# A change to a kernel

A Trainium2 kernel in Tile. Each change is traced through the code before it is run; then its result is given, and at the end why.

## The inputs

From the reference program:

~~~python
D_MODEL = 2048
BATCH = 1
SEQ = 512
DEPTH = 1
D_MIX = D_MODEL
D_RWKV = D_MIX // 2
RWKV_HEAD = 64
RWKV_HEADS = D_RWKV // RWKV_HEAD
D_POOL = D_MIX - D_RWKV
POOL_WINDOWS = (2, 4, 8, 16)
N_POOL_GROUPS = len(POOL_WINDOWS)
POOL_GROUP = D_POOL // N_POOL_GROUPS
DECAY_LORA = max(32, int(round(1.8 * D_RWKV ** 0.5 / 32)) * 32)
AAA_LORA = max(32, int(round(1.8 * D_RWKV ** 0.5 / 32)) * 32)
GATE_LORA = max(32, int(round(0.6 * D_RWKV ** 0.8 / 32)) * 32)
RWKV_SPLITS = (D_RWKV, 2 * D_RWKV, 3 * D_RWKV, 3 * D_RWKV + DECAY_LORA, 3 * D_RWKV + DECAY_LORA + AAA_LORA)
N_RWKV_COLS = 3 * D_RWKV + DECAY_LORA + AAA_LORA + GATE_LORA
D_IN = N_RWKV_COLS + D_POOL
D_FF = ((8 * D_MODEL // 3 + 255) // 256) * 256
CONV_WIDTH = 3
N_MOD = 6
RMS_EPS = 1e-6
GN_EPS = 64e-5
L2_EPS = 1e-12
kernel_name = 'hymba_rwkv7_pool_convffn_adaln'
_drawn_inputs = setup_inputs
def setup_inputs(seed: int = 0) -> dict:
    key = jax.random.key(seed)
    ks = jax.random.split(key, 27)
    L = DEPTH
    def nrm(k, shape, scale):
        return jax.random.normal(k, shape, jnp.float32) * scale
    ratio = jnp.arange(D_RWKV, dtype=jnp.float32) / (D_RWKV - 1)
    w0 = (-7.0 + 5.0 * ratio ** 0.85 + 0.5)[None, :] + nrm(ks[5], (L, D_RWKV), 0.1)
    return {
        'x': nrm(ks[0], (BATCH, SEQ, D_MODEL), 1.0),
        'c': nrm(ks[1], (BATCH, D_MODEL), 1.0),
        'w_ada': nrm(ks[2], (L, D_MODEL, N_MOD * D_MODEL), D_MODEL ** -0.5),
        'b_ada': nrm(ks[3], (L, N_MOD * D_MODEL), 0.01),
        'norm1_g': 1.0 + nrm(ks[4], (L, D_MODEL), 0.05),
        'w_in': nrm(ks[6], (L, D_MODEL, D_IN), D_MODEL ** -0.5),
        'mu_shift': jax.random.uniform(ks[7], (L, N_RWKV_COLS), jnp.float32),
        'w0': w0,
        'w2': nrm(ks[8], (L, DECAY_LORA, D_RWKV), 0.5 * DECAY_LORA ** -0.5),
        'a0': nrm(ks[9], (L, D_RWKV), 0.1),
        'a2': nrm(ks[10], (L, AAA_LORA, D_RWKV), AAA_LORA ** -0.5),
        'g2': nrm(ks[11], (L, GATE_LORA, D_RWKV), GATE_LORA ** -0.5),
        'k_k': 0.85 + nrm(ks[12], (L, D_RWKV), 0.05),
        'k_a': 1.0 + nrm(ks[13], (L, D_RWKV), 0.05),
        'r_k': nrm(ks[14], (L, RWKV_HEADS, RWKV_HEAD), 0.1),
        'ln_x_w': 1.0 + nrm(ks[15], (L, D_RWKV), 0.05),
        'ln_x_b': nrm(ks[16], (L, D_RWKV), 0.01),
        'pool_w': nrm(ks[17], (L, N_POOL_GROUPS, POOL_GROUP, POOL_GROUP), POOL_GROUP ** -0.5),
        'pool_b': nrm(ks[18], (L, N_POOL_GROUPS, POOL_GROUP), 0.01),
        'pool_scale': 1.0 + nrm(ks[19], (L, D_POOL), 0.05),
        'w_out': nrm(ks[20], (L, D_MIX, D_MODEL), D_MIX ** -0.5),
        'norm2_g': 1.0 + nrm(ks[21], (L, D_MODEL), 0.05),
        'w_up': nrm(ks[22], (L, D_MODEL, 2 * D_FF), D_MODEL ** -0.5),
        'conv_w': nrm(ks[23], (L, CONV_WIDTH, 2 * D_FF), CONV_WIDTH ** -0.5),
        'conv_b': nrm(ks[24], (L, 2 * D_FF), 0.01),
        'w_down': nrm(ks[25], (L, D_FF, D_MODEL), D_FF ** -0.5),
        'norm_f_g': 1.0 + nrm(ks[26], (D_MODEL,), 0.05),
    }
def setup_inputs(seed=0):
    import zlib
    import numpy as np
    out = dict(_drawn_inputs(seed))
    spreads = {}
    factors = {'b_ada': 3.512,
     'w2': 2.745,
     'a0': 5.366,
     'ln_x_w': 4.883,
     'ln_x_b': 46.041,
     'pool_b': 8.0,
     'pool_scale': 2.686,
     'conv_b': 8.0}
    for name, (base, spread) in spreads.items():
        noise = np.random.default_rng([zlib.crc32(name.encode()), seed]).standard_normal(out[name].shape)
        drawn = base * np.exp(spread * noise) if base else spread * noise
        out[name] = jnp.asarray(drawn.astype(out[name].dtype))
    for name, factor in factors.items():
        out[name] = (out[name] * factor).astype(out[name].dtype)
    return out
~~~

## The kernel

This version passes the check below. Parts that the changes do not touch are left out, as marked.

~~~python
from contextlib import ExitStack
import numpy as np
import concourse.bass as bass
import concourse.tile as tile
from concourse import mybir
from concourse._compat import with_exitstack
F32 = mybir.dt.float32
F32R = mybir.dt.float32r
BF16 = mybir.dt.bfloat16
AF = mybir.ActivationFunctionType
ALU = mybir.AluOpType
PSUM = bass.MemoryType.PSUM
P = 128
T = 512
D = 2048
KT = D // P
NF = 44
NP = 8
NC = 4
L = 64
NL = T // L
WC = 512
# ... lines 23 to 32 left out
Q = float(np.exp(-0.5))
# ... lines 34 to 36 left out
for _name, _w in (
    ("b_ada", 96), ("n1", 16), ("n2", 16), ("nf", 16), ("mu", 27), ("w0", 8), ("a0", 8),
# ... lines 39 to 45 left out
for _p in range(1, NP):
# ... lines 47 to 50 left out
def block_kernel(ctx, tc, a, out, stop=None, dbg=None):
    nc = tc.nc
    V, S, G, PE = nc.vector, nc.scalar, nc.gpsimd, nc.tensor
    cp = ctx.enter_context(tc.tile_pool(name="const", bufs=1))
    hctx = ExitStack()
    tp = hctx.enter_context(tc.tile_pool(name="tables", bufs=1, side="right"))
    wp = hctx.enter_context(tc.tile_pool(name="wts", bufs=2, side="right"))
    actp = hctx.enter_context(tc.tile_pool(name="act", bufs=1, side="right"))
# ... lines 59 to 62 left out
    hmat = tp.tile([P, 3, P], F32, tag="hmat", name="hmat")
    nc.sync.dma_start(hmat, a["cmat"][:, 2:5, :])
    ident, ones = (cmat[:, i, :] for i in range(2))
# ... lines 66 to 73 stand in the diff
    lanei = tp.tile([64, 16, 16], F32, tag="lanei", name="lanei")
    nc.sync.dma_start(lanei, a["lanei"][:, :, :])
    prec = tp.tile([P, 16], F32, tag="prec", name="prec")
# ... lines 77 to 79 left out
    def cols(name, lo, hi):
        return vec[:, COLS[name] + lo : COLS[name] + hi]
    eps = cp.tile([P, 3], F32, tag="eps", name="eps")
    nc.gpsimd.memset(eps[:, 0:1], 1e-6)
    nc.gpsimd.memset(eps[:, 1:2], 64e-5)
    nc.gpsimd.memset(eps[:, 2:3], 0.0)
    drv = cp.tile([P, 27 + 8 + 8], F32, tag="drv", name="drv")
    V.tensor_scalar(drv[:, 0:27], cols("mu", 0, 27), -1.0, 1.0, op0=ALU.mult, op1=ALU.add)
# ... lines 88 to 90 left out
    gsc1 = cp.tile([P, KT], F32, tag="gsc1", name="gsc1")
    gsc2 = cp.tile([P, KT], F32, tag="gsc2", name="gsc2")
    b1p = cp.tile([P, KT], F32, tag="b1p", name="b1p")
    V.tensor_scalar_add(b1p, cols("b_ada", 16, 32), 1.0)
    def load_weights(src):
        raw = wp.tile([P, WC], F32, tag="wraw", name="wraw", bufs=4)
        nc.sync.dma_start(raw, src)
        return raw
    def split_weights(raw, eng=V):
        hi = wp.tile([P, WC], F32R, tag="whi", name="whi", bufs=3)
        S.copy(hi, raw)
        lo = wp.tile([P, WC], F32R, tag="wlo", name="wlo", bufs=3)
        eng.tensor_tensor(lo, raw, hi[:, :].bitcast(F32), op=ALU.subtract)
        return hi, lo
    def mm3(ps, wh, wl, xh, xl, start, stop, more=False):
        PE.matmul(ps, wh, xh, start=start, stop=False, skip_group_check=more)
        PE.matmul(ps, wh, xl, start=False, stop=False, skip_group_check=more)
        return PE.matmul(ps, wl, xh, start=False, stop=stop, skip_group_check=more)
    def project(ps, src, acts, start=True, stop=True, engs=(V,)):
        n = len(acts)
        for k0 in range(0, n, WC // P):
            wh, wl = split_weights(load_weights(src[:, k0 * P : k0 * P + WC]), engs[k0 // 4 % len(engs)])
            for kk in range(WC // P):
                k = k0 + kk
                sl = slice(kk * P, (kk + 1) * P)
# ... lines 116 to 120 left out
    def split_act(k, src):
        hi, lo = slots(k)
# ... lines 123 to 126 left out
        V.scalar_tensor_tensor(tmp, x, scale, rstd, op0=ALU.mult, op1=ALU.mult)
        S.activation(hi, tmp, AF.Identity, bias=bias)
        V.scalar_tensor_tensor(lo, tmp, bias, hi.bitcast(F32), op0=ALU.add, op1=ALU.subtract)
    def rms_stats(ps, acts, start=True, stop=True):
# ... lines 131 to 144 left out
    mixd = [tc.dram_tile([P, T], F32, name=f"mixd{i}") for i in range(16)]
# ... lines 146 to 151 left out
    if True:
# ... lines 153 to 162 left out
        with tc.tile_pool(name="ps00", bufs=1, space=PSUM) as ps00:
            pst = ps00.tile([P, NC], F32, tag="st", name="pst")
            acc = p0.tile([P, T], F32, tag="sacc", name="sacc")
            for k in range(KT):
                if k == 0:
                    S.activation(acc, xs[k], AF.Square)
                    continue
                sq = p0.tile([P, T], F32, tag="sq", name="sq", bufs=2)
                S.activation(sq, xs[k], AF.Square)
# ... lines 172 to 174 left out
            rms_bcast(psb, rms_rows(p0, pst, NC), NC)
            S.copy(rstd, psb)
        psctx = ExitStack()
        psa = psctx.enter_context(tc.tile_pool(name="psa", bufs=1, space=PSUM))
        pf = [psa.tile([P, T], F32, tag=t, name="pf") for t in ("mm0", "mm1", "pa0", "pa1")]
        for t in ("pb", "py"):
# ... lines 181 to 183 left out
        for k in range(KT):
            for part in (1, 0):
                j = part * 16 + k
                wa = p0.tile([P, D], F32, tag="wa", name="wa", bufs=4)
                nc.sync.dma_start(wa, a["ada1"][j, :, :])
                jk = p0.tile([P, D], BF16, tag="jk", name="jk", bufs=1)
# ... lines 190 to 194 left out
            h = p0.tile([P, T], F32, tag="h", name="h", bufs=2)
            hi, lo = slots(k)
            modulate(hi[:, :], lo[:, :], h, xs[k], rstd, gsc1[:, k : k + 1], mod[:, k : k + 1])
            H.append((hi, lo))
            for i0 in range(0, 8, WC // P):
                wh, wl = split_weights(load_weights(a["win0"][k, :, i0 * P : i0 * P + WC]))
                for ii in range(WC // P):
                    sl = slice(ii * P, (ii + 1) * P)
                    mm3(pf[i0 + ii], wh[:, sl], wl[:, sl], *H[k], start=k == 0, stop=k == KT - 1)
# ... lines 204 to 206 left out
    actx = ExitStack()
    ra = actx.enter_context(tc.tile_pool(name="ra", bufs=1))
    LAT = {"P": 0.3, "V": 0.2, "S": 0.2, "Q": 0.0}
# ... lines 210 to 215 stand in the diff
        def when(self, t, n=1):
            def fn():
                f = sorted(self.free.values())
                return max(t() if callable(t) else t, f[n - 1]) if len(f) >= n else None
            return fn
# ... lines 221 to 224 left out
        def give(self, tag, t):
            self.free[tag] = t
    mm, pa = Banks(("mm0", "mm1")), Banks(("pa0", "pa1"))
    class Pair:
        pass
    qs = [Pair() for p in range(NP)]
    chains = []
    free_at = {"P": 0.0, "V": 0.0, "S": 0.0, "Q": 0.0}
    def spawn(prio, gen):
        chains.append([prio, gen, next(gen)])
    def run():
        while chains:
            best = {}
            for c in chains:
                eng, busy, after = c[2]
# ... lines 240 to 242 left out
                t = max(t, free_at.get(eng, 0.0))
                best.setdefault(eng, []).append((t, c[0]() if callable(c[0]) else c[0], busy, c))
            pick = None
            for eng, ops in best.items():
# ... lines 247 to 253 left out
            eng = c[2][0]
            if eng in free_at:
                free_at[eng] = t + busy
# ... lines 257 to 265 left out
    def r8(t):
        return t[:, 0:512].rearrange("p (s j) -> p s j", s=8)
    def jl(j):
        return slice(j * L, (j + 1) * L)
    def rktile(name):
        return ra.tile([P, T], F32, tag="rk", name=name, bufs=3)
    def vtile(name):
        return ra.tile([P, T], F32, tag="v", name=name, bufs=2)
    def rpad(name):
        return ra.tile([P, 16 + T], F32, tag="rpad", name=name, bufs=4)
    def shift1(ps, m, dst):
        S.activation(dst, ps, AF.Copy, scale=drv[:, m : m + 1])
    def shift2(ps, m, dst):
        V.scalar_tensor_tensor(dst[:, 1:T], ps[:, 0 : T - 1], col("mu", m), dst[:, 1:T], op0=ALU.mult, op1=ALU.add)
    sg = ra.tile([P, NL, L + 1], F32, tag="sg", name="sg")
    fdecs = [ra.tile([P, NL, 1], F32, tag=f"fdec{i}", name="fdec") for i in range(2)]
    gd = ra.tile([P, NL, P], F32, tag="gd", name="gd")
    xwa, xg1, xg2 = (ra.tile([P, T], F32, tag=n, name=n) for n in ("xwa", "xg1", "xg2"))
    modq = ra.tile([P, NA, 48], F32, tag="modq", name="modq")
    def load_lw(p):
        qs[p].lw = ra.tile([P, P], F32, tag="lw", name="lw")
        nc.sync.dma_start(qs[p].lw, a["lora"][p, :, 0, :])
    def load_pw(gi):
        t = ra.tile([P, T], F32, tag="post", name="pw") if gi == 3 else rktile("pw")
# ... lines 290 to 292 left out
    def opening():
        pf0 = [PF0 - 0.69 * (7 - i) for i in range(8)]
        up = [None, None]
        for i, (m, dst) in enumerate(((24, xwa), (25, xg1), (26, xg2), (0, None), (8, None), (16, None))):
# ... lines 297 to 302 left out
            if i < 4:
                (mm if i < 2 else pa).give(("mm0", "mm1", "pa0", "pa1")[i], t)
# ... lines 305 to 315 left out
        for i in range(2):
            up[i] = rpad("upad")
            V.memset(up[i][:, 0:16], 0.0)
            t = yield "S", 0.5, pf0[6 + i]
# ... lines 320 to 326 stand in the diff
        return (0, 2.5, 4)[min(2, max(0, wnext[0] - cur[0]))]
    def weights():
        land = {0: 0.5, 1: 1.0}
        for i in range(4 * NTILE):
            wnext[0] = i
            if i + 2 < 4 * NTILE and i + 2 not in land:
# ... lines 333 to 339 stand in the diff
            t = yield "V", 0.63, t
            lo = wp.tile([P, WC], F32R, tag="wlo", name="wlo", bufs=3)
            V.tensor_tensor(lo, raw, hi[:, :].bitcast(F32), op=ALU.subtract)
            wsplits.append((hi, lo))
            tblock[i] = t
    def projection():
        for ti in range(NTILE):
            if ti % 3 == 2 and ti < 21:
                load_lw(ti // 3 + 1)
                qs[ti // 3 + 1].tlw = free_at["P"] + 5.0
            for b in range(4):
                for kk in range(4):
                    k = 4 * b + kk
                    for i in range(3):
                        first = k == 0 and i == 0
                        blk = lambda n=4 * ti + b: tblock.get(n)
                        t = yield "P", 0.229, ((lambda blk=blk: None if blk() is None else mm.when(blk())())
                                               if first else blk)
                        if first:
                            ps, tag = mm.take()
                        if kk == 0 and i == 0:
                            wh, wl = wsplits.pop(0)
                        sl = slice(kk * P, (kk + 1) * P)
# ... lines 363 to 368 stand in the diff
    def evict(ti, ps, tag, t):
        if ti < 21:
            p, i = ti // 3 + 1, ti % 3
# ... lines 372 to 377 left out
            mm.give(tag, t)
            if i == 0:
                q.rk = []
            if i < 2:
                q.rk.append((dst, t))
            else:
                q.v, q.made = (dst, t), t
        else:
# ... lines 386 to 390 left out
            S.copy(u[:, 16:], ps)
            mm.give(tag, t)
            if i == 0:
                upads[gi] = [load_pw(gi), u]
            elif gi:
                spawn(5, pool_group(gi, upads[gi][0], [upads[gi][1], u], t))
            else:
                upads[gi].append(u)
    def pool_front(gi, upad, t):
        win = WINS[gi]
        zs = []
        for i in range(2):
            cur_, lo, step = upad[i], 1, 1
            while step < win:
                t = yield "V", 0.64, t
                nxt = rpad("sw")
                V.tensor_add(nxt[:, lo:], cur_[:, lo:], cur_[:, lo - step : 16 + T - step])
                cur_ = nxt
                step *= 2
                lo += step
            z = upad[i][:, 16:]
            t = yield "V", 1.0, t
            edge = ra.tile([P, 16], F32, tag="edge", name="edge")
            V.tensor_mul(edge[:, 0:win], cur_[:, 16 : 16 + win], prec[:, 0:win])
            V.tensor_sub(edge[:, 0:win], edge[:, 0:win], z[:, 0:win])
            V.scalar_tensor_tensor(z, cur_[:, 16:], 1.0 / win, z, op0=ALU.mult, op1=ALU.subtract)
            V.tensor_copy(z[:, 0:win], edge[:, 0:win])
            zs.append(z)
# ... lines 419 to 425 stand in the diff
            j = gi * 2 + d
            mx = rpad("mxp")[:, 16:]
            t2 = yield "S", 0.68, t1
            S.activation(mx, ps, AF.Identity, bias=drv[:, 35 + j : 36 + j], scale=col("psc", j))
            pa.give(tag, t2)
            if gi:
                yield "Q", 0.35, t2
                nc.sync.dma_start(mixd[8 + j], mx)
            else:
                last_mix.append(split_act(14 + d, mx))
# ... lines 436 to 441 left out
    def load_cq(kq):
        t = ra.tile([P, AT], F32, tag="cq", name="cq")
        nc.sync.dma_start(t, cact[0:1, kq * AT : (kq + 1) * AT].partition_broadcast(P))
        cqs.append(t)
    def load_ada(n):
        t = ra.tile([P, AT], F32, tag="war", name="war", bufs=WARB)
        nc.sync.dma_start(t, a["ada2"][n // 48, n % 48, :, :])
        was.append(t)
    def ada_rows():
# ... lines 451 to 455 left out
        land = {}
        for n in range(WARB - 1):
            t = yield "Q", 0.35, 0.0
            load_ada(n)
            land[n] = t + 5.0
        for n in range(n_all):
            kq, j = divmod(n, 48)
            t = yield "V", ADAB, max(land[n], tcq, 3.0 + n * step)
# ... lines 464 to 469 left out
            if n + WARB - 1 < n_all:
                tq = yield "Q", 0.35, 0.0
                load_ada(n + WARB - 1)
                land[n + WARB - 1] = tq + 4.5
    def stage_a(p, q):
        yield "-", 0.0, have(q, "made")
        (r, tr), (k, tk), (v, tv) = q.rk[0], q.rk[1], q.v
        lw = q.lw
        sq = ra.tile([P, T], F32, tag="sq", name="sq")
# ... lines 479 to 485 stand in the diff
        PE.matmul(psal, lw[64:128, :], xwa[64:128, :], start=True, stop=True)
        t = yield "S", 1.85, t
        S.activation(sg[:, :, 1 : L + 1], ch(psw), AF.Sigmoid, bias=col("w0", p))
        pa.give(tagw, t)
        al = q.al = ra.tile([P, T], F32, tag="al", name="al")
        ta = yield "S", 0.6, t
        S.activation(al, psal, AF.Sigmoid, bias=col("a0", p))
        pa.give(taga, ta)
        if p == 0:
            yield "S", 1.2, ta
            for xg in (xg1, xg2):
# ... lines 497 to 499 left out
        cs = ra.tile([P, NL, L + 1], F32, tag="cs", name="cs")
# ... lines 501 to 503 left out
        mid = ra.tile([P, NL, 1], F32, tag="mid", name="mid")
        t = yield "V", 0.9, t
        V.tensor_copy(mid, cs[:, :, L // 2 : L // 2 + 1])
        V.tensor_sub(cs, cs, mid[:, :, :].to_broadcast([P, NL, L + 1]))
        ep = ra.tile([P, NL, L + 1], F32, tag="ep", name="ep")
        te = yield "S", 0.6, t
        S.activation(ep, cs, AF.Exp, scale=-Q)
# ... lines 511 to 517 stand in the diff
        t = yield "V", 0.65, t
        V.tensor_scalar_max(inv, psn, 1e-24)
        pa.give(tag, t)
        t = yield "S", 0.6, t
        S.activation(inv, inv, AF.Ln)
        t = yield "S", 0.6, t
        S.activation(inv, inv, AF.Exp, scale=-0.5)
        fdec = q.fdec = fdecs[p % 2]
        yield "V", 0.16, max(te, tm)
        V.tensor_mul(fdec[:, 0 : NL - 1, :], ep[:, 0 : NL - 1, L : L + 1], em[:, 1:NL, 0:1])
        t = yield "V", 0.68, t
        V.scalar_tensor_tensor(inv, k, col("kk", p), inv, op0=ALU.mult, op1=ALU.mult)
        bt = q.bt = ra.tile([P, T], F32, tag="bt", name="bt", bufs=2)
        t2 = yield "V", 0.63, t
        V.tensor_mul(bt, inv, al)
        t2 = yield "V", 0.63, max(t2, tm)
        V.tensor_mul(ch(bt), ch(bt), em[:, :, 1 : L + 1])
        spawn(3, stage_k(p, q, t2))
        if p > 1:
            tl = yield "-", 0.0, have(qs[p - 2], "left")
            t = max(t, tl)
        ar = q.ar = ra.tile([P, 2, NL, L], F32, tag="ar", name="ar", bufs=2)
        yield "V", 0.63, max(te, t)
        V.scalar_tensor_tensor(ar[:, 0, :, :], ch(inv), -1.0, ep[:, :, 0:L], op0=ALU.mult, op1=ALU.mult)
        t = yield "V", 0.63, max(te, t)
        V.tensor_mul(ar[:, 1, :, :], ch(r), ep[:, :, 1 : L + 1])
# ... lines 544 to 550 stand in the diff
            tn = yield "V", 0.63, t
            V.tensor_mul(sb[:, 4 * h : 4 * h + 4, 0:2, :], pss[h][0][:, :].rearrange("p (c i t) -> p c i t", c=NC, i=2),
# ... lines 553 to 559 stand in the diff
            tn = yield "Q", 0.33, tn
            nc.sync.dma_start(dn[8 * b : 8 * b + 8, :, :].rearrange("s i j -> i s j"),
                              nt[16 * b : 16 * b + 16, :, 16 * (b % 4) : 16 * (b % 4) + 16])
        nl = ra.tile([64, 16, 16], F32, tag="nl", name="nl")
# ... lines 564 to 570 stand in the diff
            n = 15 - s
            t = yield "V", 0.36, t
            pv = prod[:, 0 : s * n].rearrange("p (j t) -> p j t", j=s)
            yv = xyl[:, 1, 0:s, s + 1 : 16]
            V.tensor_tensor(pv, xyl[:, 1, 0:s, s : s + 1].to_broadcast([64, s, n]),
                            nl[:, s : s + 1, s + 1 : 16].to_broadcast([64, s, n]), op=ALU.mult)
            V.tensor_add(yv, yv, pv)
# ... lines 578 to 580 left out
        dx = tc.dram_tile([64, 2, 16, 16], F32, name=f"dx{p}")
        t = yield "Q", 0.35, t
        nc.sync.dma_start(dx[:, :, :, :], xyl)
# ... lines 584 to 592 stand in the diff
        t = yield "S", 0.72, t
        S.activation(al, al, AF.Identity, bias=drv[:, 27 + p : 28 + p], scale=col("ka", p))
        t = yield "V", 0.63, t
        V.tensor_mul(k, k, al)
        kt = q.kt = ra.tile([P, T], F32, tag="kt", name="kt", bufs=2)
        t1 = yield "V", 0.63, t
        V.tensor_mul(ch(kt), ch(k), em[:, :, 1 : L + 1])
# ... lines 600 to 606 stand in the diff
        t = yield "V", 0.63, t
        V.tensor_mul(bv, psb, v)
        pa.give(tag, t)
    def scores(banks, keys, ar):
        for c, e, h, j, s in items:
            PE.matmul(banks[h][HS[e], c * 2 * L : (c + 1) * 2 * L], keys[HS[h], jl(j)], ar[HS[h], :, j, :],
# ... lines 613 to 615 left out
    def btile(tag="pb"):
        return psa.tile([P, 2, T], F32, tag=tag, name=tag)
    def stage_b(p, q):
        yield "-", 0.0, lambda: max(q.tkt, q.ar_made) if hasattr(q, "tkt") and hasattr(q, "ar_made") else None
        sb, ar, bt, kt, fdec = q.sb, q.ar, q.bt, q.kt, q.fdec
        v = q.v[0]
        nt = sb[:, :, 0, :]
# ... lines 623 to 629 stand in the diff
        V.tensor_mul(sk, pk[:, :, :].rearrange("p h (c i t) -> p (h c) i t", c=NC, i=2),
                     masks[:, None, :, :].to_broadcast([P, 8, 2, L]))
        tpb = tsk
        for n in range(4):
            src = (lambda c: v[:, c * P : (c + 1) * P],
                   lambda c: ar[:, 0, 2 * c : 2 * c + 2, :].rearrange("p e t -> p (e t)"),
# ... lines 636 to 645 stand in the diff
        if p:
            yield "-", 0.0, have(qs[p - 1], "done")
# ... lines 648 to 654 stand in the diff
        tlv = yield "S", 0.52, t
        S.copy(rw[:, :, 1, :], r8(pl))
        pa.give(tagl, tlv)
        py = btile("py")
        more = {"start": False, "skip_group_check": True}
        yield "P", 0.6, max(tt, tpy)
# ... lines 661 to 702 stand in the diff
                      stop=True)
        ts = []
        for h, eng in enumerate("SV"):
            ts.append((yield eng, (0.55, 0.63)[h], t))
            (S.copy, V.tensor_copy)[h](rw[:, 4 * h : 4 * h + 4, :, :],
                                       pt[:, h, :].rearrange("p (s i d) -> p s i d", s=4, i=2))
        t = yield "P", 1.05, max(ts)
        pg = btile()
        for c, e, h, j, s in items:
            PE.matmul(pg[HS[h], e, c * 2 * L : (c + 1) * 2 * L], rw[HS[e], s, 0, :], sb[HS[e], s, 1:3, :], start=True,
                      stop=True)
# ... lines 714 to 720 stand in the diff
        for h in range(2):
            tg = yield "V", 0.63, t
            V.tensor_tensor(gd[HS[h], :, HS[h]].rearrange("p (c e) k -> p e c k", e=2), zg[HS[h], :, :, 1, :],
                            ident[HS[h], None, None, HS[h]].to_broadcast([64, 2, NC, L]), op=ALU.add)
        hs = rw[:, :, 0, :]
        hi = slice(NC * L, 2 * NC * L)
        t = yield "V", 0.63, t2
        V.tensor_tensor(hs.rearrange("p (c e) d -> p e c d", e=2),
                        py[:, :, 0 : NC * L].rearrange("p e (c d) -> p e c d", c=NC),
                        fdec[:, :, :].rearrange("p (c e) o -> p e c o", e=2).to_broadcast([P, 2, NC, L]), op=ALU.mult)
        zq = ar[:, 1, :, :].rearrange("p (c e) t -> p e c t", e=2)
        tz = yield "V", 0.63, t2
        V.tensor_tensor(zq, zq, zg[:, :, :, 0, :], op=ALU.add)
# ... lines 734 to 784 stand in the diff
    def all_b():
        for p in range(NP):
            yield from stage_b(p, qs[p])
# ... lines 788 to 792 left out
    qs[0].tlw = 5.0
    pw3 = load_pw(3)
    mm.free.clear()
    pa.free.clear()
    free_at["P"] = PF0
    with tc.manual_schedule():
        for prio, gen in ((0, opening()), (1, all_b()), (2, all_a()), (weights_prio, weights()), (6, projection()), (7, ada_rows())):
            spawn(prio, gen)
# ... lines 801 to 806 left out
    def load_mix(i):
        t = wp.tile([P, WC], F32, tag="wraw", name="mxl", bufs=4)
        nc.sync.dma_start(t, mixd[MIX_ORDER[i]])
        M.append(split_act(i, t))
    def out_block(f, k0):
        return project(pss[f], a["wout"][f, :, k0 * P : (k0 + 4) * P], M[k0 : k0 + 4], start=k0 == 0, stop=k0 == KT - 4)
# ... lines 813 to 822 left out
    pb, py = btile(), btile("py")
    pss = [pb[:, 0, :], pb[:, 1, :], py[:, 0, :], py[:, 1, :]]
# ... lines 825 to 835 left out
    rb = ctx.enter_context(tc.tile_pool(name="rb", bufs=1, reuse_waits="tile"))
    psm = ctx.enter_context(tc.tile_pool(name="psm", bufs=8, space=PSUM, reuse_waits="tile"))
    HT = T // 2
    H0, H1 = slice(0, HT), slice(HT, T)
    QW = 4 * P
# ... lines 841 to 867 left out
        V.scalar_tensor_tensor(x, ps, gate, x, op0=ALU.mult, op1=ALU.add)
# ... lines 869 to 894 left out
        ps = bank()[:, 0:HT]
# ... lines 896 to 928 left out
    ea = ctx.enter_context(tc.tile_pool(name="ea", bufs=1, reuse_waits="tile"))
# ... lines 930 to 932 left out
    ub = ctx.enter_context(tc.tile_pool(name="ub", bufs=1, side="right", reuse_waits="tile"))
# ... lines 934 to 943 left out
    def wsplit(src):
# ... lines 945 to 947 left out
        hi = pool.tile([P, 2 * QW], F32R, tag="whi" + tag, name="uhi")
        S.copy(hi[:, 0:n], src)
        lo = pool.tile([P, 2 * QW], F32R, tag="wlo" + tag, name="ulo")
        lo_of[0] = V.tensor_tensor(lo[:, 0:n], src, hi[:, 0:n].bitcast(F32), op=ALU.subtract)
        return hi, lo
    def product(ps, w, Y, start=True):
# ... lines 954 to 969 left out
        ps = bank()[:, 0:HT]
        product(ps, w[:, W1], Y11)
        S.copy(s_[:, H1], ps)
        ps = bank()[:, 0:HT]
# ... lines 974 to 978 left out
    def combos():
        for g in range(2):
# ... lines 981 to 990 left out
            t2 = wide("t2")
# ... lines 992 to 1020 left out
        S.activation(y, u, AF.Identity, bias=cb, scale=c2)
# ... lines 1022 to 1047 left out
    A = []
# ... lines 1049 to 1063 left out
    for n, j in enumerate(order):
# ... lines 1065 to 1074 left out
        pa = bank()[:, 0:HT]
# ... lines 1076 to 1098 left out
        product(pa, r2, T2, start=j < NB)
# ... lines 1100 to 1126 left out
        V.scalar_tensor_tensor(jk, wa, 1.0, cb, op0=ALU.mult, op1=ALU.mult, accum_out=mod[:, 80 + i : 81 + i])
# ... lines 1128 to 1136 left out
    def down(ps, f, h, acts, blocks=(0, 8, 16)):
# ... lines 1138 to 1160 left out
        ps = pss[f] if f < 4 else bank()
# ... lines 1162 to 1176 left out
    A = A2
# ... lines 1178 to 1182 left out
        V.scalar_tensor_tensor(x2(f), s_.t, gate(f), x2(f), op0=ALU.mult, op1=ALU.add)
# ... lines 1184 to 1186 left out
        ps = bank()[:, 0:HT]
# ... lines 1188 to 1191 left out
        S.activation(x2(f, slice(lo, hi)), x2(f, slice(lo, hi)), AF.Identity, bias=eps[:, 2:3], scale=col("nf", f))
    def finish(hs, q, rstd, eng=V, store=nc.sync):
        x = x2q[q][:, :, hs]
        eng.tensor_tensor(x, x, rstd[:, None, :].to_broadcast([P, 4, HT]), op=ALU.mult)
        store.dma_start(out[:, 4 * q : 4 * q + 4, hs], x)
    for f in range(NWF):
        if f == 0:
            pss = down_four(1, A)
        load_x2(f)
        load_x2(f + NWF)
        ps = pss[f] if f < 4 else bank()
        if f >= 4:
            down(ps, f, 1, A)
        last_residual(f, ps, 0, T)
    for f in range(NWF, KT):
        down_half(0, f)
    for f in range(NWF, KT):
# ... lines 1209 to 1217 left out
    rs = Slot("rs")
    S.copy(rs[:, H0], rstd)
    finish(H1, 0, rs[:, H0], G, G)
    for q in range(1, 4):
        finish(H1, q, rstd, V, (nc.sync, S)[q % 2])
def pack(x, c, w_ada, b_ada, norm1_g, w_in, mu_shift, w0, w2, a0, a2, g2, k_k, k_a, r_k, ln_x_w, ln_x_b,
         pool_w, pool_b, pool_scale, w_out, norm2_g, w_up, conv_w, conv_b, w_down, norm_f_g):
    f = np.float32
    A = lambda t: np.asarray(t, f)
    C = np.ascontiguousarray
    o = {}
    def tall(v):
        return A(v).reshape(-1, P).T
    vec = np.zeros((P, NCOL), f)
    def put(name, v):
        v = tall(v)
        vec[:, COLS[name] : COLS[name] + v.shape[1]] = v
# ... lines 1235 to 1240 stand in the diff
    put("cw", A(conv_w[0]).reshape(-1)); put("cb", conv_b[0])
    o["vec"] = vec
    o["c"] = A(c)
    o["xT"] = C(A(x)[0].T.reshape(KT, P, T).transpose(1, 0, 2))
    wa = A(w_ada[0]).T.reshape(96, P, D)
    o["ada1"] = C(wa[:32])
    o["ada2"] = C(wa[32:80].reshape(48, P, NA, D // NA).transpose(2, 0, 1, 3))
    o["ada3"] = C(wa[80:])
    wi = A(w_in[0])
    starts = {"T0": 3072, "T1": 3200, "T2": 3328}
    for p in range(NP):
        for i, n in enumerate("rkv"):
            starts[f"{n}{p}"] = i * 1024 + p * P
        starts[f"u{p}"] = 3360 + p * P
# ... lines 1255 to 1261 stand in the diff
        k, n = w.shape
        return C(w.reshape(k // P, P, n // P, P).transpose(2, 1, 0, 3)).reshape(n // P, P, k)
    o["wout"] = ftiles(C(A(w_out[0]).reshape(KT, P, D)[MIX_ORDER]).reshape(D, D))
    wu = A(w_up[0]).reshape(D, 2, NF, P).transpose(0, 2, 1, 3).reshape(D, 88 * P)
    o["wup"] = ftiles(wu)
    o["wdn"] = ftiles(A(w_down[0]))
    lora = np.zeros((NP, P, 3, P), f)
# ... lines 1269 to 1275 stand in the diff
    eye = np.eye(P, dtype=f)
    bo = (i[:, None] // 64 == i[None] // 64).astype(f)
# ... lines 1278 to 1289 stand in the diff
def kernel(**inputs):
    import concourse.bacc as bacc
    from concourse.bass_utils import run_bass_kernel_spmd
# ... lines 1293 to 1298 left out
    out = nc.dram_tensor("out", (P, KT, T), F32, kind="ExternalOutput").ap()
# ... lines 1300 to 1303 left out
    return np.ascontiguousarray(y.transpose(1, 0, 2).reshape(D, T).T.reshape(1, T, D))
~~~

## The check

Each version is built for the chip and then run in the instruction-level simulator with its race detector on. The run must end, and the outputs must be finite and agree with the reference within bounds. A version can fail by a data race, a semaphore race, a deadlock, NaN or inf, wrong values, a read of memory that it has not written, or a refusal by the build. The simulator fills memory that was never written with NaN and refuses most reads of bytes that still belong to an earlier tile. Tile gives a tile its slot at its first write; tiles of one tag take their slots in the order in which the code first writes them, while other ready work may be reordered; a deadlock over slots is found when the kernel is built.

## Change 1, to the kernel above

~~~diff
--- before.py
+++ after.py
@@ -66,8 +66,8 @@
     bones, bmean, cent = (hmat[:, i, :] for i in range(3))
     masks = tp.tile([P, 2, L], F32, tag="masks", name="masks")
     nc.sync.dma_start(masks, a["mask2"][:, :, :])
-    mlev = tp.tile([P, 2, 64], F32, tag="mlev", name="mlev")
-    nc.sync.dma_start(mlev, a["mlev"][:, :, :])
+    mlev = tp.tile([P, 32], F32, tag="mlev", name="mlev")
+    nc.sync.dma_start(mlev, a["mlev"][:, :])
     scanm = tp.tile([P, NL, L + 1], F32, tag="scanm", name="scanm")
     nc.gpsimd.memset(scanm, 1.0)
     nc.gpsimd.memset(scanm[:, :, 0:1], 0.0)
@@ -210,6 +210,11 @@
     HS = (slice(0, 64), slice(64, 128))
     items = [(c, e, h, 2 * c + e, 4 * h + c) for c in range(NC) for e in range(2) for h in range(2)]
     diag = [(s, e) for s in range(8) for e in range(2)]
+    BS = tuple(slice(32 * b, 32 * b + 32) for b in range(4))
+    def half32(b):
+        return slice(32 * (b % 2), 32 * (b % 2) + 32)
+    def r32(t):
+        return t[:, 0:256].rearrange("p (s j) -> p s j", s=8)
     class Banks:
         def __init__(self, tags):
             self.tags, self.free = tags, {t: 0.0 for t in tags}
@@ -320,7 +325,7 @@
             S.copy(up[i][:, 16:], pf[6 + i])
         spawn(5, pool_group(3, pw3, up, t))
     opened = [None] * 3
-    tblock, cur = {}, [0]
+    tblock, cur, nunit = {}, [0], [6]
     wsplits = []
     wnext = [0]
     def weights_prio():
@@ -333,7 +338,7 @@
                 t = yield "Q", 0.35, 0.0
                 load_block(i + 2)
                 land[i + 2] = t + 3.8
-            t = yield "S", 0.58, (lambda i=i: land[i] if i <= cur[0] + 2 else None)
+            t = yield "S", 0.58, (lambda i=i: land[i] if 12 * i <= nunit[0] + 18 else None)
             raw = blocks.pop(0)
             hi = wp.tile([P, WC], F32R, tag="whi", name="whi", bufs=3)
             S.copy(hi, raw)
@@ -363,6 +368,7 @@
                         xh, xl = H[k]
                         w, x = ((wh, xh), (wh, xl), (wl, xh))[i]
                         PE.matmul(ps, w[:, sl], x, start=first, stop=k == KT - 1 and i == 2)
+                        nunit[0] += 1
                 cur[0] += 1
             spawn(0, evict(ti, ps, tag, t))
     upads = {}
@@ -419,7 +425,7 @@
         return zs, t
     def pool_back(gi, zs, pw, t):
         for d in range(2):
-            t1 = yield "P", 1.75, pa.when(t)
+            t1 = yield "P", 2.1, pa.when(t)
             ps, tag = pa.take()
             for i in range(2):
                 PE.matmul(ps, pw[:, i, d * P : (d + 1) * P], zs[i], start=i == 0, stop=i == 1)
@@ -479,7 +485,7 @@
         ts = yield "S", 0.65, tk
         S.activation(sq, k, AF.Square, scale=col("kk", p))
         tx = qs[0].xwa if p == 0 else 0.0
-        t = yield "P", 1.3, pa.when(max(q.tlw, tx), 2)
+        t = yield "P", 1.25, pa.when(max(q.tlw, tx), 2)
         psw, tagw = pa.take()
         psal, taga = pa.take()
         PE.matmul(psw, lw[0:64, :], xwa[0:64, :], start=True, stop=True)
@@ -511,7 +517,7 @@
         em = q.em = ra.tile([P, NL, L + 1], F32, tag="em", name="em")
         tm = yield "S", 0.6, t
         S.activation(em, cs, AF.Exp, scale=Q)
-        t = yield "P", 0.9, pa.when(ts)
+        t = yield "P", 1.1, pa.when(ts)
         psn, tag = pa.take()
         PE.matmul(psn, bones, sq, start=True, stop=True)
         inv = sq
@@ -544,7 +550,7 @@
         q.tar = t
         q.ar_made = t
         sb = q.sb = ra.tile([P, 8, 3, L], F32, tag="sb", name="sb", bufs=2)
-        t = yield "P", 1.05, pa.when(max(t, t2), 2)
+        t = yield "P", 1.25, pa.when(max(t, t2), 2)
         pss = [pa.take() for h in range(2)]
         scores([pss[0][0], pss[1][0]], bt, ar)
         for h in range(2):
@@ -553,7 +559,7 @@
                          masks[:, None, :, :].to_broadcast([P, NC, 2, L]))
             pa.give(pss[h][1], tn)
         nt = sb[:, :, 0, :]
-        x4 = q.x4 = ra.tile([P, 8, 2, 64], F32, tag="x4", name="x4", bufs=2)
+        x4 = q.x4 = ra.tile([P, 8, 2, 32], F32, tag="x4", name="x4", bufs=2)
         G.memset(x4, 0.0)
         dn = tc.dram_tile([64, 16, 16], F32, name=f"dn{p}")
         for b in range(8):
@@ -564,7 +570,7 @@
         t = yield "Q", 0.35, tn + 2.4
         nc.sync.dma_start(nl, dn[:, :, :])
         xyl = ra.tile([64, 2, 16, 16], F32, tag="xyl", name="xyl")
-        t = yield "V", 0.4, t + 3.6
+        t = yield "V", 0.4, t + 4.2
         V.tensor_add(xyl[:, 1, :, :], nl, lanei)
         prod = ra.tile([64, 56], F32, tag="prod", name="prod")
         for s in range(1, 15):
@@ -584,9 +590,9 @@
         t += 3.4
         for b in range(8):
             t = yield "Q", 0.33, t
-            nc.sync.dma_start(x4[16 * b : 16 * b + 16, :, :, 16 * (b % 4) : 16 * (b % 4) + 16],
+            nc.sync.dma_start(x4[16 * b : 16 * b + 16, :, :, 16 * (b % 2) : 16 * (b % 2) + 16],
                               dx[8 * b : 8 * b + 8, :, :, :].rearrange("s w i j -> i s w j"))
-        q.inverted = t + 2.4
+        q.inverted = t + 3.9
     def stage_k(p, q, t):
         (r, tr), (k, tk), (v, tv) = q.rk[0], q.rk[1], q.v
         al, em = q.al, q.em
@@ -600,7 +606,7 @@
         q.tkt = t1
         t = yield "V", 0.68, t
         V.scalar_tensor_tensor(k, r, col("rk", p), k, op0=ALU.mult, op1=ALU.mult)
-        t = yield "P", 0.9, pa.when(t)
+        t = yield "P", 1.1, pa.when(t)
         psb, tag = pa.take()
         PE.matmul(psb, bones, k, start=True, stop=True)
         bv = q.bv = ra.tile([P, T], F32, tag="bv", name="bv", bufs=2)
@@ -623,7 +629,7 @@
         tok = ra.tile([P, 2, 8, L], F32, tag="tok", name="tok")
         rw = ra.tile([P, 8, 2, L], F32, tag="rw", name="rw")
         sk = ra.tile([P, 8, 2, L], F32, tag="sk", name="sk")
-        t = yield "P", 1.05, max(q.tkt, q.ar_made)
+        t = yield "P", 1.25, max(q.tkt, q.ar_made)
         pk = btile()
         scores([pk[:, h, :] for h in range(2)], kt, ar)
         tsk = yield "V", 1.17, t
@@ -636,10 +642,13 @@
                    lambda c: kt[:, c * P : (c + 1) * P],
                    lambda c: bt[:, c * P : (c + 1) * P])[n]
             dst = (tok[:, 0, :, :], rw[:, :, 0, :], tok[:, 1, :, :], sb[:, :, 2, :])[n]
-            t = yield "P", 0.5, pa.when(0.0)
+            t = yield "P", 0.65 if n else 1.3, pa.when(0.0)
             ps, tag = pa.take()
             for c in range(NC):
-                PE.transpose(ps[:, c * P : (c + 1) * P], src(c), ident)
+                if n:
+                    PE.transpose(ps[:, c * P : (c + 1) * P], src(c), ident)
+                else:
+                    PE.matmul(ps[:, c * P : (c + 1) * P], src(c), cent, start=True, stop=True)
             tt = yield "S", 0.52, t
             S.copy(by_head(dst), ps[:, :].rearrange("p (c h d) -> p h c d", c=NC, h=2))
             pa.give(tag, tt)
@@ -648,7 +657,7 @@
             tpy = qs[p - 1].done
         else:
             tpy = 0.0
-        t = yield "P", 0.95, pa.when(tsk)
+        t = yield "P", 1.1, pa.when(tsk)
         pl, tagl = pa.take()
         for s, e in diag:
             PE.matmul(pl[HS[e], jl(s)], sk[HS[e], s, 0, :], tok[HS[e], 0, s, :], start=True, stop=True)
@@ -661,42 +670,60 @@
         for c, e, h, j, s in items:
             PE.matmul(py[HS[h], e, jl(c)], tok[HS[e], 1, s, :], tok[HS[e], 0, s, :], start=c == 0, stop=False,
                       skip_group_check=True)
-        yield "P", 0.5, 0.0
+        yield "P", 0.6, 0.0
         for c, e, h, j, s in items:
             PE.matmul(py[HS[h], e, jl(NC + c)], tok[HS[e], 0, s, :], sk[HS[e], s, 1, :], stop=False, **more)
         t = yield "-", 0.0, have(q, "inverted")
         x4 = q.x4
         X, Y = x4[:, :, 0, :], x4[:, :, 1, :]
-        t = yield "P", 0.95, pa.when(t)
+        t = yield "P", 0.75, pa.when(t)
         pT, tag = pa.take()
-        for s, e in diag:
-            PE.matmul(pT[HS[e], jl(s)], nt[HS[e], s, :], X[HS[e], s, :], start=True, stop=True)
-        Tm = ra.tile([P, 8, 64], F32, tag="Tm", name="Tm4")
+        for s in range(8):
+            for b in range(4):
+                PE.matmul(pT[BS[b], s * 32 : s * 32 + 32], nt[BS[b], s, half32(b)], X[BS[b], s, :], start=True, stop=True,
+                          tile_position=(32 * b, 32 * b))
+        Tm = ra.tile([P, 8, 32], F32, tag="Tm", name="Tm4")
+        t = yield "V", 0.36, t
+        V.tensor_mul(Tm, r32(pT), mlev[:, None, :].to_broadcast([P, 8, 32]))
+        pa.give(tag, t)
+        t = yield "P", 1.2, max(t, tpb)
+        pX = btile()[:, 0, :]
+        for w in range(2):
+            l, r_ = (Y, Tm) if w == 0 else (Tm, Y)
+            for s in range(8):
+                o = 256 * w + s * 32
+                for b in range(4):
+                    PE.matmul(pX[BS[b], o : o + 32], l[BS[b], s, :], r_[BS[b], s, :], start=True, stop=True,
+                              tile_position=(32 * b, 32 * b))
         t = yield "V", 0.63, t
-        V.tensor_mul(Tm, r8(pT), mlev[:, 0:1, :].to_broadcast([P, 8, 64]))
-        pa.give(tag, t)
-        t = yield "P", 1.9, max(t, tpb)
-        pX = btile()
-        for w in range(2):
-            for s, e in diag:
-                l, r_ = (Y, Tm) if w == 0 else (Tm, Y)
-                PE.matmul(pX[HS[e], w, jl(s)], l[HS[e], s, :], r_[HS[e], s, :], start=True, stop=True)
-        t = yield "V", 1.17, t
-        V.tensor_add(x4, x4, pX[:, :, :].rearrange("p w (s j) -> p s w j", s=8))
-        t = yield "P", 0.95, t
+        V.tensor_add(x4, x4, pX[:, :].rearrange("p (w s j) -> p s w j", w=2, s=8))
+        tx = t
+        t = yield "P", 0.75, t
         pt = btile()
         pT, pY = pt[:, 0, :], pt[:, 1, :]
         for s, e in diag:
-            PE.matmul(pT[HS[e], jl(s)], nt[HS[e], s, :], X[HS[e], s, :], start=True, stop=True)
-        Tm = ra.tile([P, 8, 64], F32, tag="Tm", name="Tm")
-        t = yield "V", 0.63, t
-        V.tensor_mul(Tm, r8(pT), mlev[:, 1:2, :].to_broadcast([P, 8, 64]))
-        t = yield "P", 0.95, t
+            PE.matmul(pT[BS[2 * e + 1], s * 32 : s * 32 + 32], nt[BS[2 * e], s, 32:64], X[BS[2 * e], s, :], start=True,
+                      stop=True, tile_position=(64 * e, 64 * e + 32))
+        Tm = ra.tile([P, 8, 32], F32, tag="Tm", name="Tm")
+        ts = []
+        for e, eng in enumerate("VS"):
+            ts.append((yield eng, 0.33, t))
+            (V.tensor_copy, S.copy)[e](Tm[BS[2 * e + 1], :, :], r32(pT)[BS[2 * e + 1], :, :])
+        for b in range(3):
+            tn = yield "S", 0.33, tx
+            S.copy(nt[BS[b], :, half32(b)], Y[BS[b], :, :])
+        t = yield "P", 0.75, max(ts)
         for s, e in diag:
-            PE.matmul(pY[HS[e], jl(s)], Tm[HS[e], s, :], Y[HS[e], s, :], start=True, stop=True)
-        t = yield "V", 0.63, t
-        V.tensor_add(nt, Y, r8(pY))
-        t = yield "P", 1.75, t
+            PE.matmul(pY[BS[2 * e], s * 32 : s * 32 + 32], Tm[BS[2 * e + 1], s, :], Y[BS[2 * e + 1], s, :], start=True,
+                      stop=True, tile_position=(64 * e + 32, 64 * e))
+        yield "V", 0.33, tx
+        V.tensor_copy(nt[BS[3], :, half32(3)], Y[BS[3], :, :])
+        ts = [tn]
+        for e, eng in enumerate("VS"):
+            ts.append((yield eng, 0.33, t))
+            (V.tensor_copy, S.copy)[e](nt[BS[2 * e], :, 32:64], r32(pY)[BS[2 * e], :, :])
+        t = max(ts)
+        t = yield "P", 2.0, t
         pt = btile()
         for c, e, h, j, s in items:
             PE.matmul(pt[HS[e], h, c * 2 * L : (c + 1) * 2 * L], nt[HS[e], s, :], rw[HS[e], s, :, :], start=True,
@@ -714,7 +741,7 @@
         t2 = yield "P", 0.5, 0.0
         for c, e, h, j, s in items:
             PE.matmul(py[HS[h], e, jl(c)], sb[HS[e], s, 2, :], rw[HS[e], s, 1, :], stop=True, **more)
-        yield "P", 0.5, 0.0
+        yield "P", 0.65, 0.0
         for c, e, h, j, s in items:
             PE.matmul(py[HS[h], e, jl(NC + c)], rw[HS[e], s, 1, :], sb[HS[e], s, 1, :], stop=j == 0, **more)
         zg = pg[:, :, :].rearrange("p e (c i t) -> p e c i t", c=NC, i=2)
@@ -734,51 +761,53 @@
         t = max(t, tz)
         for j in range(1, NL - 1):
             o = pg[:, j % 2, jl(j // 2)]
-            t = yield "P", 0.28, t
+            t = yield "P", 0.33, t
             PE.matmul(o, gd[:, j, :], hs[:, j - 1, :], start=True, stop=True)
             t = yield "V", 0.24, t
             V.scalar_tensor_tensor(hs[:, j, :], o, fdec[:, j, :], hs[:, j, :], op0=ALU.mult, op1=ALU.add)
-        t = yield "P", 0.9, t
+        t = yield "P", 1.0, t
         for c, e, h, j, s in items:
             if j:
                 PE.matmul(py[HS[h], e, jl(NC + c)], hs[HS[h], j - 1, :], ar[HS[h], 1, j, :], stop=True, **more)
-        y = ra.tile([P, T], F32, tag="post", name="y")
-        t = yield "S", 0.52, t
-        S.copy(y[:, :].rearrange("p (c e t) -> p e c t", c=NC, e=2), py[:, :, hi].rearrange("p e (c t) -> p e c t", c=NC))
         q.left = t
-        spawn(2, post(p, q, py, y, t))
-    def post(p, q, py, y, t):
+        spawn(2, post(p, q, py, t))
+    def ec(t):
+        return t[:, :].rearrange("p (c e t) -> p e c t", c=NC, e=2)
+    def e4(t):
+        return t.rearrange("p e (c t) -> p e c t", c=NC)
+    def post(p, q, py, t):
         lg = ra.tile([P, 2, P], F32, tag="lg", name="lg")
         tl = yield "Q", 0.35, 0.0
         nc.sync.dma_start(lg, a["lora"][p, :, 1:3, :])
-        pyc = py[:, 0, :]
-        t = yield "P", 0.9, t
-        PE.matmul(pyc, cent, y, start=True, stop=True)
+        lo, hi = py[:, :, 0 : NC * L], py[:, :, NC * L : 2 * NC * L]
+        rs = ra.tile([P, 2, NC * L], F32, tag="post", name="rs")
         t = yield "S", 0.55, t
-        S.activation(y, pyc, AF.Square)
-        pv = py[:, 1, :]
-        t = yield "P", 0.9, t
-        PE.matmul(pv, bmean, y, start=True, stop=True)
-        rs = y
+        S.activation(rs, hi, AF.Square)
+        t = yield "P", 1.1, t
+        for e in range(2):
+            PE.matmul(py[:, e, 0 : NC * L], bmean, rs[:, e, :], start=True, stop=True)
         t = yield "S", 0.62, t
-        S.activation(rs, pv, AF.Ln, bias=eps[:, 1:2])
+        S.activation(rs, lo, AF.Ln, bias=eps[:, 1:2])
+        tg = yield "P", 1.6, max(t, tl + 4.5)
+        for e in range(2):
+            PE.matmul(py[:, e, 0 : NC * L], lg[:, 0, :], ec(xg1)[:, e, :, :], start=True, stop=False)
+        for n in range(4):
+            e, c = n // 2, n % 2 * 2
+            PE.matmul(py[:, e, c * L : (c + 2) * L], lg[BS[n], 1, :], ec(xg2)[BS[n], e, c : c + 2, :], start=False, stop=True,
+                      tile_position=(32 * n, 0), skip_group_check=True)
         t = yield "S", 0.58, t
         S.activation(rs, rs, AF.Exp, scale=-0.5)
-        pgt = py[:, 1, :]
-        tg = yield "P", 1.75, max(t, tl + 4.5)
-        PE.matmul(pgt, lg[:, 0, :], xg1, start=True, stop=False)
-        PE.matmul(pgt, lg[:, 1, :], xg2, start=False, stop=True)
         t = yield "V", 0.63, t
-        V.tensor_mul(rs, pyc, rs)
+        V.tensor_mul(rs, hi, rs)
         t = yield "S", 0.75, t
         S.activation(rs, rs, AF.Identity, bias=col("lnb", p), scale=col("lnw", p))
         t = yield "V", 0.63, t
-        V.tensor_add(rs, rs, q.bv)
+        V.tensor_add(e4(rs[:, :, :]), e4(rs[:, :, :]), ec(q.bv))
         t = yield "V", 0.63, max(t, tg)
-        V.tensor_mul(rs, rs, pgt)
+        V.tensor_mul(ec(q.bv), e4(rs[:, :, :]), e4(lo))
         q.done = t
         yield "Q", 0.35, t
-        nc.sync.dma_start(mixd[p], rs)
+        nc.sync.dma_start(mixd[p], q.bv)
     def all_a():
         for p in range(NP):
             yield from stage_a(p, qs[p])
@@ -1235,6 +1264,7 @@
     put("b_ada", b_ada[0]); put("n1", norm1_g[0]); put("n2", norm2_g[0]); put("nf", norm_f_g)
     mu = np.zeros(27 * P, f)
     mu[: 3360] = A(mu_shift[0])
+    mu[3328:] = np.tile(mu[3328:3360], 4)
     put("mu", mu)
     put("w0", w0[0]); put("a0", a0[0]); put("kk", k_k[0]); put("ka", k_a[0]); put("rk", A(r_k[0]).reshape(-1))
     put("lnw", ln_x_w[0]); put("lnb", ln_x_b[0]); put("pb", A(pool_b[0]).reshape(-1)); put("psc", pool_scale[0])
@@ -1255,7 +1285,7 @@
     blk = np.zeros((35, KT, P, P), f)
     for i, n in enumerate(WIN_ORDER):
         w = 32 if n == "T2" else P
-        blk[i, :, :, :w] = wi[:, starts[n] : starts[n] + w].reshape(KT, P, w)
+        blk[i] = np.tile(wi[:, starts[n] : starts[n] + w].reshape(KT, P, w), (1, 1, P // w))
     o["win0"] = C(blk[:8].transpose(1, 2, 0, 3)).reshape(KT, P, 8 * P)
     o["win1"] = C(blk[8:].transpose(0, 2, 1, 3)).reshape(27, P, KT * P)
     def ftiles(w):
@@ -1269,7 +1299,7 @@
     lora[:, 0:64, 0, :] = A(w2[0]).reshape(64, NP, P).transpose(1, 0, 2)
     lora[:, 64:128, 0, :] = A(a2[0]).reshape(64, NP, P).transpose(1, 0, 2)
     lora[:, :, 1, :] = A(g2[0])[:128].reshape(P, NP, P).transpose(1, 0, 2)
-    lora[:, 0:32, 2, :] = A(g2[0])[128:].reshape(32, NP, P).transpose(1, 0, 2)
+    lora[:, :, 2, :] = np.tile(A(g2[0])[128:].reshape(32, NP, P).transpose(1, 0, 2), (1, 4, 1))
     o["lora"] = lora
     o["poolw"] = C(A(pool_w[0]).reshape(4, 2, P, 256).transpose(0, 2, 1, 3))
     i = np.arange(P)
@@ -1278,12 +1308,8 @@
     o["cmat"] = C(np.stack([eye, np.ones((P, P), f), bo, bo / f(64), eye - bo / f(64)], 1))
     ss, tt = (i % L)[:, None], np.arange(L)[None]
     o["mask2"] = C(np.stack([ss < tt, ss <= tt], 1).astype(f))
-    ml = np.zeros((P, 2, 64), f)
-    ss = np.arange(L)[None]
-    for n, kb in enumerate((4, 5)):
-        tt = (i % L)[:, None]
-        ml[:, n] = ((tt >> kb) % 2 == 1) & ((ss >> kb) == (tt >> kb) - 1)
-    o["mlev"] = ml
+    tt, ss = (i % 32)[:, None], np.arange(32)[None]
+    o["mlev"] = C(((tt // 16 == 1) & (ss // 16 == 0)).astype(f))
     o["lanei"] = C(np.broadcast_to(np.eye(16, dtype=f), (64, 16, 16)))
     o["prec"] = C(np.broadcast_to(1.0 / np.arange(1, 17, dtype=f), (P, 16)))
     return o
~~~

### Trace

1. Hunks in order.
- `mlev` shrinks from [P,2,64] to [P,32]; `pack` rebuilds it.
- New helpers `BS`, `half32`, `r32`.
- `nunit` counter; the gate of the weight split becomes `12*i <= nunit[0]+18`. Touches tags `whi`, `wlo` (bufs=3).
- Many yield costs change (pool_back, stage_a, stage_k, stage_b); they alter emission order only.
- `x4` becomes [P,8,2,32]; its fill DMA uses column `16*(b%2)`.
- For n=0 the transpose of `v` becomes a matmul with `cent`.
- Inversion levels rewritten with 32×32 `tile_position` matmuls into `pT` (a `pa` bank), `pX` (bank 0 of `btile()`), `pt` banks 0 and 1; `Tm` is [P,8,32]; `nt` is rebuilt by block copies.
- The `y` copy goes; `post` reads `py` directly, tag `post` tile `rs` [P,2,256], new gate matmuls with `tile_position=(32*n,0)`; result stored through `q.bv`.
- `pack`: `mu`, T2 weights and `lora[:,:,2]` tiled four times over partitions.

2. Weight gate. Does the new gate stall the Python scheduler or overrun `whi`? `nunit` starts at 6 and gains 12 per block. Block 0 needs 0 ≤ 24, block 2 needs 24 ≤ 24, block 3 needs 36 ≤ nunit+18, so nunit ≥ 18: block 0 fully emitted. Block i needs 12(i−2) matmuls emitted, so blocks 0..i−3 are done, the same condition as `i <= cur[0]+2`. With three slots, block i reuses the slot of i−3, whose readers are already emitted. No stall and no slot cycle.

3. `x4` fill. b=0: partitions 0–15, columns 0:16; b=1: 16–31, 16:32; b=2: 32–47, 0:16; b=7: 112–127, 16:32. All within 32 columns, after `G.memset(x4, 0.0)`. Each 32-partition block holds two diagonal 16×16 blocks. `mlev` is 1 for row%32 ≥ 16 and column < 16, the old level-4 mask folded to 32 columns. Shapes agree.

4. Centering of v. `PE.matmul(ps[...], src(c), cent)` gives v^T·cent, with `cent` = I − blockmean, symmetric; each token's value vector is centred per head. The recurrence is linear in v along the value dimension, so y arrives centred, replacing the removed `cent` matmul. `bv` still uses the raw `v`. Both operands are F32 in SBUF, the output is F32 PSUM, and the four column ranges are disjoint with no accumulation. Sound.

5. Level-1 matmuls into `pT`. For s=0: b=0 rows 0–31 to partitions 0–31, columns 0:32; b=1 tile (32,32), `nt[32:64,s,32:64]`; b=3 tile (96,96). All four land in one bank from four row tiles. The Trainium skill, "PSUM — Partial Sum Buffer", quotes the vendor that different row tiles cannot access one bank together, and reports the measured error for different row tiles on one bank × quadrant. Here each row tile b writes only quadrant b, so each bank × quadrant has one row tile. Operand and output start partitions match the tile positions. The same holds for `pX`: offsets 0..255 (w=0) and 256..511 (w=1) fill one bank exactly. By the measured rule, no collision.

6. Level-2 matmuls. `pT[BS[2e+1]]` comes from rows `BS[2e]`: e=0 tile (0,32), e=1 tile (64,96): quadrants 1 and 3, one row tile each. `pY[BS[2e]]` comes from rows 32 and 96 into quadrants 0 and 2 of bank 1. `Tm` is written only on BS[1] and BS[3] and read only there. The V and S copies read one bank in quadrants 1 and 3 (then 0 and 2): different quadrants. `nt` rebuild: BS[0..3] at `half32(b)` from Y, BS[0] and BS[2] at 32:64 from `pY`. BS[1] and BS[3] at 0:32 keep the masked scores, zero under `ss < tt` since row ≥ 32 > column. The copies into `nt` follow the emitted level-2 reads and Tile orders them across engines. The block form matches the old Y + Tm^T·Y.

7. `post`, first half. `rs` = hi², written whole ([P,2,256]). The `bmean` matmuls overwrite `lo` of each bank with start=True, which clears bits, not data, so `hi` survives. `lo` was last read by the `hs` product in stage_b. `Ln` reads `lo` into `rs`, and the gate matmuls are emitted after it. The layouts `e4(rs)`, `ec(q.bv)` and `e4(lo)` are all p e c t. Closed.

8. `post`, gate matmuls. First `PE.matmul(py[:, e, 0:256], lg[:,0,:], ec(xg1)[:,e])`, K=128, all 128 partitions, start=True, for e=0 and e=1. Then the loop:
- n=0: e=0, c=0, out `py[:,0,0:128]`, rows 0–31, tile (0,0).
- n=1: e=0, c=2, out `py[:,0,128:256]`, rows 32–63, tile (32,0).
- n=2: e=1, c=0, out `py[:,1,0:128]`, tile (64,0).
- n=3: e=1, c=2, out `py[:,1,128:256]`, tile (96,0).

`py` is [P,2,512] F32, so index e is one 2 KiB bank. Arithmetic is right: the tiled `xg2` and `lg[:,1]` repeat on every quadrant, bits are set on columns 0:256, and each adds once.

9. Do n=0 and n=1 collide? Both write bank 0 of `py` over all 128 partitions, all four quadrants, from row tiles 0 and 32, 128 columns each, back to back on PE. The Trainium skill, "TensorE: Matmul & The Clock Gate", states that matmuls on distinct row groups run concurrently, starting about 4 ns apart; in-order start and end does not keep them apart. Per the PSUM page cited in step 5, two writes from different row tiles of one tiling mode into one bank × quadrant raise the collision at four or more columns, and software must synchronise them. Tile gives two TensorE instructions queue order only. The loop has no yield, no other engine's read and no manual dependency between n=0 and n=1; `skip_group_check=True` concerns accumulation groups and adds no wait. Disjoint columns do not help, as the conflict is by bank × quadrant. n=2 and n=3 repeat it on bank 1. This arises for pair p=0 and every later pair.

10. Is the printed passing code doing the same? Its `items` loops send `HS[h]` and `HS[e]` row tiles to banks indexed by the row tile (`scores` uses `banks[h]` with rows `HS[h]`; `pg[HS[h], e]` with rows `HS[e]`), and `diag` loops pair row tile with its own quadrants. One exception: `py[HS[h], e]` with rows `HS[h]`, again own quadrants. So step 9 is a new pattern. A second new case: the rows-`HS[h]` writes and earlier rows-`HS[e]` writes are unchanged, so they add nothing.

11. Removed `y` copy. It formerly carried `q.left`; now `left` is the PE time, an emission gate only, and slot reuse of `ar` and `sb` stays tracked by Tile. Stage_b of the next pair still waits on `done` before taking `py`. Tag `post` keeps 2 KiB per partition; SBUF use falls.

12. Weighing. Steps 2–8 and 11 close. The one open fault is the bank conflict of step 9, present on every schedule because the two matmuls are adjacent in the PE queue. A build refusal over the new tile positions is less likely, since they match the start partitions. The forecast is a PSUM bank conflict in the first `post`, with a fair chance that the detector treats same-queue matmuls as ordered and the version passes.

Verdict before the run: it fails with a data race (chance of passing: 36 in 100).

### Result

The version failed with a data race.

~~~text
PsumBankConflict: PSUM bank conflict (core 0): PE WRITE(py_1470) and the earlier PE WRITE(py_1470) both use PSUM bank 6, partitions 0-31, and nothing orders them: the earlier instruction is PE instruction #958 and engine PE is only synchronized with PE instructions through #951. PSUM collision: two Tensor Engine matmuls from different row tiles (stationary operands at SBUF partitions 0 and 32, tiling mode 32x128) write the same PSUM bank quadrant (partitions 0-127 and 0-127) without ordering. The PE array runs different row tiles of one tiling mode concurrently; on trn2 this is NRT error 1004 (PSUM_COLLISION) at 4 or more fp32 columns per matmul and silently wrong sums at 1-2 columns.
Prior Instruction I-2132 :  PE Matmult out=[dt.float32@py_1470_set:[[1024, 128], [1, 128]]] in=[dt.float32@xg2_1062_set:[[512, 32], [128, 2], [1, 64]], dt.float32@lg_2079_set+128:[[256, 32], [1, 128]]] start_tensor_calc=False stop_tensor_calc=True tile_size=(32, 128) tile_position=(0, 0) 
Current Instruction I-2133 :  PE Matmult out=[dt.float32@py_1470_set+128:[[1024, 128], [1, 128]]] in=[dt.float32@xg2_1062_set+16640:[[512, 32], [128, 2], [1, 64]], dt.float32@lg_2079_set+8320:[[256, 32], [1, 128]]] start_tensor_calc=False stop_tensor_calc=True tile_size=(32, 128) tile_position=(32, 0) 
~~~

## Trying a fix

Step 9 found this fault. Instruction I-2132 is its `n=0` (partition 0) and I-2133 its `n=1` (partition 32, offset 128), both on PSUM bank 6 of `py_1470`. The repair tried here leaves each bank of `py` one row tile in this loop, for `n=2` and `n=3` too.

~~~diff
--- before.py
+++ after.py
@@ -792,8 +792,7 @@
         for e in range(2):
             PE.matmul(py[:, e, 0 : NC * L], lg[:, 0, :], ec(xg1)[:, e, :, :], start=True, stop=False)
-        for n in range(4):
-            e, c = n // 2, n % 2 * 2
-            PE.matmul(py[:, e, c * L : (c + 2) * L], lg[BS[n], 1, :], ec(xg2)[BS[n], e, c : c + 2, :], start=False, stop=True,
-                      tile_position=(32 * n, 0), skip_group_check=True)
+        for e in range(2):
+            PE.matmul(py[:, e, 0 : NC * L], lg[BS[e], 1, :], ec(xg2)[BS[e], e, :, :], start=False, stop=True,
+                      tile_position=(32 * e, 0), skip_group_check=True)
         t = yield "S", 0.58, t
         S.activation(rs, rs, AF.Exp, scale=-0.5)
~~~

Bank 0 now takes only row tile 0 and bank 1 only row tile 32, so the two small matmuls may overlap without sharing a bank. Each adds its 32 rows once over all 256 columns, because the rows are tiled copies. The `xg1` matmul before them uses all 128 rows; the message limits the conflict to row tiles of one tiling mode, yet tile 32 behind it is untested. Wrong values hidden so far are the other risk. Chance of passing: 75 in 100.

The patched version stopped with an error in the simulator.

~~~text
RuntimeError: Attempt to read from psum tensor py_1470 but that data is in the middle of an accumulation group. 
~~~

### A second try, on top of the first

The bank conflict is not reported any more; a second fault of the same loop now shows, which the first try kept. The message names only `py_1470`, read in the middle of an accumulation group, and neither reader nor columns. In `post` the `lg[:, 0, :]` matmul opens a group on `py[:, e, 0:256]` with start=True, stop=False and no skip flag. Its only closer, the `lg[BS[e], 1, :]` matmul, has stop=True but also `skip_group_check=True`, so likely its stop is not entered in the group record and the read of `lo` finds the group open. The printed matmuls of stage_b into `py` pass the flag on opener and closer alike. For a group opened under the check, the closer must take part in the check. Its region now equals the opener's, so the flag can go, which tightens the check instead of skipping it.

~~~diff
--- before.py
+++ after.py
@@ -794,5 +794,5 @@
         for e in range(2):
             PE.matmul(py[:, e, 0 : NC * L], lg[BS[e], 1, :], ec(xg2)[BS[e], e, :, :], start=False, stop=True,
-                      tile_position=(32 * e, 0), skip_group_check=True)
+                      tile_position=(32 * e, 0))
         t = yield "S", 0.58, t
         S.activation(rs, rs, AF.Exp, scale=-0.5)
~~~

Opener and closer now both count and cover the same 128 partitions and 256 columns of each bank, so each group opens and closes once before `V.tensor_mul` reads `hi` and then `lo`. The remaining risks are that the record ties a group to its row tile, that the open group came from another matmul, and wrong values in steps the simulator had not yet reached. The matching regions make the first unlikely. Chance of passing: 77 in 100.

The patched version passed the check.

The run confirms both repairs together: one row tile per bank in this loop, and a closing matmul that counts in the group check. The patched version was not run on a chip. The first try removes the bank conflict; the second leaves the matmuls and their order as they were and changes only what the group check records. It gives up two of the four row tiles and uses 256 columns each instead of 128. The copies of `xg2` and `lg[:, 1, :]` on `BS[2]` and `BS[3]` now go unread. No other printed place needs mending.

## Why change 1 failed

The rule for the bank comes from the Trainium skill, "PSUM — Partial Sum Buffer": different row tiles of one tiling mode may not write one bank × quadrant unsynchronised, and disjoint columns do not help. Before the change the gate matmuls used all 128 rows, so no row tiles were in play. On a chip this fault would show too, as error 1004 at this width.

The second fault is one of bookkeeping. The simulator refuses a read inside an accumulation group that is open in its record. The `lg[:, 0, :]` matmul opened one under the check, and a `stop=True` on a matmul with `skip_group_check=True` did not close it. Removing that flag alone made the run pass, which bears this out. The old closer, `PE.matmul(pgt, lg[:, 1, :], xg2, start=False, stop=True)`, carried no such flag. The values were not at stake: the same page says that a chip treats `last_mm` like no flag, so this fault would not show there.

The trace in hindsight. Step 9 decided the first run. Step 10 miscounts with its "One exception": the `items` loop that writes `pt[HS[e], h, ...]` from rows `HS[e]` is a second one whose bank is not indexed by the row tile. It also keeps to its own quadrants, so the conclusion of the step stands.

The result settles the doubt of step 12: the detector does not count PE queue order as ordering across row tiles of one tiling mode that write one bank × quadrant. But "The one open fault" of step 12 was too few. Step 8 checked bits and sums, and step 9 noted that `skip_group_check=True` "concerns accumulation groups". Neither asked whether such a closer ends a group whose opener lacks the flag. The conflict hid that fault until the first try.

The patched version keeps the 32×32 matmuls of steps 5 and 6 and passes, so the build and the simulator accept them; that settles nothing about the chip. Step 2 assumed that `cur` and `nunit` follow only printed lines. Step 4's linearity argument and step 11's "SBUF use falls" rested partly on left-out lines.

To carry over. When a full-height matmul is split into row tiles with `tile_position=(32 * n, 0)`, list bank × quadrant for each tile's output. Two row tiles of one tiling mode must not share one without a wait or an explicit drain between them, even on disjoint columns. Then, for the simulator's record, pair each opener with its closer: a group opened under the group check needs a closer without `skip_group_check=True` before it is read.
